# A change to a kernel

A Trainium2 kernel in raw Bass for eight cores. Each change is traced through the code before it is run; then its result is given, and at the end why.

## The inputs

From the reference program:

~~~python
D_MODEL = 1024
BATCH = 1
SEQ = 1024
DEPTH = 1
CHUNK = 64
PLE_DIM = 256
EPS = 1e-6
A_HEADS = 8
A_HEAD_DIM = 64
A_WIDTH = A_HEADS * A_HEAD_DIM
A_LOOKBACK = 8
A_BAND = A_LOOKBACK + 1
REL_CLIP = 128
N_REL = 2 * REL_CLIP + 1
B_HEADS = 4
B_KEY_DIM = 128
B_VAL_DIM = 128
B_QK_WIDTH = B_HEADS * B_KEY_DIM
B_V_WIDTH = B_HEADS * B_VAL_DIM
CONV_WIDTH = 4
B_CONV_CH = 2 * B_QK_WIDTH + B_V_WIDTH
D_FF = ((8 * D_MODEL // 3 + 255) // 256) * 256
N_BRANCH = 2
SPLIT_A = 3 * A_WIDTH
SPLIT_CONV = SPLIT_A + B_CONV_CH
SPLIT_Z = SPLIT_CONV + B_V_WIDTH
SPLIT_BETA = SPLIT_Z + B_HEADS
SPLIT_DECAY = SPLIT_BETA + B_HEADS
D_IN = SPLIT_DECAY + N_BRANCH * D_MODEL
kernel_name = "hybrid_chunked_attn_gated_deltanet_block"
_drawn_inputs = setup_inputs
def setup_inputs(seed: int = 0) -> dict:
    key = jax.random.key(seed)
    ks = jax.random.split(key, 24)
    f32 = jnp.float32
    def nrm(k, shape, scale):
        return jax.random.normal(k, shape, f32) * scale
    def gain(k, shape):
        return 1.0 + 0.1 * jax.random.normal(k, shape, f32)
    x = jax.random.normal(ks[0], (BATCH, SEQ, D_MODEL), f32)
    p = jax.random.normal(ks[1], (DEPTH, BATCH, SEQ, PLE_DIM), f32)
    g_mix = gain(ks[2], (DEPTH, D_MODEL))
    w_in = nrm(ks[3], (DEPTH, D_MODEL, D_IN), D_MODEL ** -0.5)
    conv_w = nrm(ks[4], (DEPTH, CONV_WIDTH, B_CONV_CH), CONV_WIDTH ** -0.5)
    a_log = jnp.log(jax.random.uniform(ks[5], (DEPTH, B_HEADS), f32, 1.0, 16.0))
    dt = jnp.exp(jax.random.uniform(ks[6], (DEPTH, B_HEADS), f32,
                                    np.log(1e-3), np.log(1e-1)))
    dt_bias = dt + jnp.log(-jnp.expm1(-dt))
    rel_bias = nrm(ks[7], (DEPTH, A_HEADS, N_REL), 0.1)
    w_onorm = gain(ks[8], (DEPTH, B_VAL_DIM))
    w_branch_a = nrm(ks[9], (DEPTH, A_WIDTH, D_MODEL), A_WIDTH ** -0.5)
    w_branch_b = nrm(ks[10], (DEPTH, B_V_WIDTH, D_MODEL), B_V_WIDTH ** -0.5)
    w_out = nrm(ks[11], (DEPTH, D_MODEL, D_MODEL), D_MODEL ** -0.5)
    g_ffn = gain(ks[12], (DEPTH, D_MODEL))
    w_gate_up = nrm(ks[13], (DEPTH, D_MODEL, 2 * D_FF), D_MODEL ** -0.5)
    w_down = nrm(ks[14], (DEPTH, D_FF, D_MODEL), D_FF ** -0.5)
    g_ple = gain(ks[15], (DEPTH, D_MODEL))
    w_ple_gate = nrm(ks[16], (DEPTH, D_MODEL, D_MODEL), D_MODEL ** -0.5)
    w_ple_proj = nrm(ks[17], (DEPTH, PLE_DIM, D_MODEL), PLE_DIM ** -0.5)
    g_final = gain(ks[18], (D_MODEL,))
    return {"x": x, "p": p, "g_mix": g_mix, "w_in": w_in, "conv_w": conv_w,
            "a_log": a_log, "dt_bias": dt_bias, "rel_bias": rel_bias, "w_onorm": w_onorm,
            "w_branch_a": w_branch_a, "w_branch_b": w_branch_b, "w_out": w_out,
            "g_ffn": g_ffn, "w_gate_up": w_gate_up, "w_down": w_down,
            "g_ple": g_ple, "w_ple_gate": w_ple_gate, "w_ple_proj": w_ple_proj,
            "g_final": g_final}
def setup_inputs(seed=0):
    import zlib
    import numpy as np
    out = dict(_drawn_inputs(seed))
    spreads = {}
    factors = {'rel_bias': 8.0, 'g_ple': 3.601}
    for name, (base, spread) in spreads.items():
        noise = np.random.default_rng([zlib.crc32(name.encode()), seed]).standard_normal(out[name].shape)
        drawn = base * np.exp(spread * noise) if base else spread * noise
        out[name] = __import__('jax').numpy.asarray(drawn.astype(out[name].dtype))
    for name, factor in factors.items():
        out[name] = (out[name] * factor).astype(out[name].dtype)
    return out
~~~

## The kernel

This version passes the check below. Parts that the changes do not touch are left out, as marked.

~~~python
# ... lines 1 to 3 stand in the diff
from contextlib import ExitStack
CORES, P, D = 8, 128, 1024
S = 1024
KT = D // P
HALF = KT // 2
TILES = S // P
OWN = S - P
A_HEADS, A_DIM, LOOKBACK, REL_CLIP, CHUNK = 8, 64, 8, 128, 64
PAIRS = A_HEADS // 2
# ... lines 13 to 16 left out
BANK = 512
B_HEADS, B_DIM, CONV = 4, 128, 4
# ... lines 19 to 21 left out
ROUNDS = TILES // 2
MATS = TILES * B_HEADS
# ... lines 24 to 28 left out
C_IDENT, C_ONES, C_CUM, C_MASK, C_ONORM, C_FOLD = 0, P, 2 * P, 3 * P, 4 * P, 5 * P
# ... lines 30 to 35 left out
N_PARAM = P_G8 + 8 * KT
THIRDS = ((0, OLD), (OLD, OLD + HALFW), (OLD + HALFW, S))
class Job:
    def __init__(self, kind, pieces, tokens=None, feature=None):
        self.kind, self.pieces, self.tokens, self.feature = kind, pieces, tokens, feature
# ... lines 41 to 66 left out
JOBS, N_EARLY = early_jobs()
Z_JOB = next(j for j, job in enumerate(JOBS) if job.kind == "z")
FIRST_MID = JOBS[Z_JOB].pieces[0][0]
# ... lines 70 to 96 left out
LATE, LATE_ORDER, N_BLOCKS = late_jobs(N_EARLY)
FIRST_LATE = LATE[("out", 0)].pieces[0][0]
N_WIDE = FIRST_MID
JOB_MARK, BLOCK_MARK, MARKED = {}, {}, set()
# ... lines 101 to 107 stand in the diff
    return LATE[name] if isinstance(name, tuple) else JOBS[name]
_last_use = {job_of(name).pieces[i][0]: (name, i) for name, i in _order}
# ... lines 110 to 119 left out
EARLY_RAW, WIDE_RAW, EARLY_W, MID_W, LATE_W = 2, 1 + TILES, 3, 4, 5
OLD_W = EARLY_W + MID_W + LATE_W
# ... lines 122 to 128 stand in the diff
for _n in range(N_WIDE + len(ONCE_AT), N_BLOCKS):
    RAW_SLOT.append(RAW + MORE_AT.index(_n) if _n in MORE_AT else _in_turn.pop(0))
    _in_turn.append(RAW_SLOT[_n])
def raw_slot(n):
    return RAW_SLOT[n]
# ... lines 134 to 149 left out
    last = before(w_slot, n)[0]
# ... lines 151 to 158 left out
RAW_BEFORE = [before(raw_slot, n) for n in range(N_BLOCKS)]
# ... lines 160 to 171 left out
def steps_of_pieces():
    steps = []
# ... lines 174 to 181 stand in the diff
            steps.append([(j, i) for i in range(KT)])
    gates = [(j, i) for j in range(Z_JOB + 1, len(JOBS)) for i in range(KT)]
# ... lines 184 to 189 left out
PIECES = steps_of_pieces()
ATTENTION0 = len(PIECES) - ATTENTION_SLOTS
ENDED = [[j for j, i in pieces if i == KT - 1] for pieces in PIECES]
# ... lines 193 to 203 left out
EMPTIED_BY_ACT = [job.kind in ("value", "z", "gate") for job in JOBS]
EMPTIED = [sum(1 for m in range(j + 1) if EMPTIED_BY_ACT[m] == EMPTIED_BY_ACT[j]) for j in range(len(JOBS))]
def end_of(j):
    return next((n for n, js in enumerate(ENDED) if j in js), -1)
# ... lines 208 to 212 left out
LEVELS0 = 37
RECURSION0 = LEVELS0 + 3
def stages():
    at = {}
    def put(step, name, n=0):
# ... lines 218 to 228 left out
    for h, step in enumerate(HEAD_STEPS):
# ... lines 230 to 240 left out
        step = TAPS_AT.get(f, end_of(j) + 1)
# ... lines 242 to 249 left out
    for step, count in SOLVES_AT.items():
# ... lines 251 to 269 left out
    last = c0 + 3 * (TILES - 1)
# ... lines 271 to 273 left out
    for n, step in enumerate((c0 + 10, c0 + 16, last + 3, ATTENTION0 - 1)):
# ... lines 275 to 298 left out
def raw_order():
    def freed(n):
# ... lines 301 to 307 stand in the diff
    return sorted(range(EARLY_RAW, first), key=lambda n: (freed(n), n)) + list(range(first, N_BLOCKS))
RAW_ORDER = raw_order()
def hybrid_block(nc, x_t, x_own, p_t, blocks, consts_d, params_d, gains_d, bias_d, out_d, gc_rows):
# ... lines 311 to 313 left out
    with ctx:
        BASE, K = 16512, 1024
        PAD = CONV - 1
        def at(name, shape, dt, offset):
            return nc.alloc_sbuf_tensor_at(name, shape, dt, offset=BASE + int(offset) + (64 if offset >= 104 * K else 0))
# ... lines 319 to 336 left out
        gcb = [at(f"gcb{n}", [P, TILES, P], f32, (114 + 4 * n) * K) for n in range(2)]
# ... lines 338 to 344 stand in the diff
        Tc = at("Tc", [P, MATS, SUB], f32, 114 * K)
        TTc = at("TTc", [P, MATS, SUB], f32, 203 * K)
# ... lines 347 to 352 left out
        R, w_, state, kept = four("R", 96), four("w_", 98), four("state", 22), four("kept", 102)
# ... lines 354 to 380 left out
        def tiny(name, n):
            off[0] += (n * 4 + 31) // 32 * 32
            return at(name, [P, n], f32, off[0] - (n * 4 + 31) // 32 * 32)
        params = tiny("params", N_PARAM)
        gates8 = tiny("gates8", TILES * 8)
# ... lines 386 to 391 stand in the diff
        ssx, ss_eps, ln_x, rstd_x = tiny("ssx", 8), tiny("ss_eps", 4), tiny("ln_x", 4), tiny("rstd_x", 4)
# ... lines 393 to 399 stand in the diff
        def w_part(n, a):
            s = w_slot(n)
            if s < EARLY_W:
                return w_early[s][a][:, :]
            if s < EARLY_W + MID_W:
                s -= EARLY_W
                return h_new[:, a, 2 * s:2 * s + 2, 0:BANK]
            if s == OLD_W:
                return w_old[a][:, :]
            return w_late[s - EARLY_W - MID_W][a][:, :]
# ... lines 410 to 412 left out
        def raw_block(n):
            r = raw[raw_slot(n)][:, :]
            return r.rearrange("p (k n) -> p k n", k=2) if EARLY_W <= w_slot(n) < EARLY_W + MID_W else r
        ident = consts[:, C_IDENT:C_IDENT + P]
# ... lines 417 to 426 left out
        pair_b = ctx.enter_context(nc.psum_tensor("pair_b", [P, 2 * BANK], f32))
        acc = [acc2[:, n * BANK:(n + 1) * BANK] for n in range(2)]
        one = [one2[:, n * BANK:(n + 1) * BANK] for n in range(2)]
# ... lines 430 to 434 left out
        tok_ps, kk_ps = by_head(one2[:, :]), by_head(pair_b[:, :])
        turn_ps, state_ps = by_head(one[0]), by_head(one[1])
# ... lines 437 to 439 left out
        n64_ps = u64_ps = blocks_of(pair_b[:, 0:BANK], 64)
        def sem(name):
# ... lines 442 to 451 stand in the diff
        bias_loaded = [sem(f"bias_loaded{n}") for n in range(A_HEADS // 2)]
        gc_stored = sem("gc_stored")
        hi_made, lo_made, multiplied, emptied_dve, emptied_act = sems(
            "hi_made lo_made multiplied emptied_dve emptied_act")
        h_hi_made, h_lo_made, sq_act, sq_added, sum_ready, rstd_made, rows_made, cols_ready, cols_read = sems(
            "h_hi_made h_lo_made sq_act sq_added sum_ready rstd_made rows_made cols_ready cols_read")
        wg_zeroed, wg_hi, wg_made, g8_ready = sems("wg_zeroed wg_hi wg_made g8_ready")
        rate_made, decay_in, decay_ln, g_made, gc_ready, gc_read, gct_ready, gct_made, gc_done, gdiff_made = sems(
            "rate_made decay_in decay_ln g_made gc_ready gc_read gct_ready gct_made gc_done gdiff_made")
        tap_made, conv_made, silu_made = sems("tap_made conv_made silu_made")
        tok_ready, kk_ready, squares_made, ss_made, r_made, cb_made, dec_made, kdec_made, aT_made, diag_made, ck_made = sems(
            "tok_ready kk_ready squares_made ss_made r_made cb_made dec_made kdec_made aT_made diag_made ck_made")
        tt_made, inv_made, spread_made, spread_pool, t64_made, n32_ready, ns32_made, u32_ready, t32_made, n64_ready, ns64_made, u64_ready, tt_final = sems(
            "tt_made inv_made spread_made spread_pool t64_made n32_ready ns32_made u32_ready t32_made n64_ready ns64_made u64_ready tt_final")
        v_ready, vtok_made, ks_ready, R_made, tr_ready, w_made, ds_ready, kept_made, state_made = sems(
            "v_ready vtok_made ks_ready R_made tr_ready w_made ds_ready kept_made state_made")
        kq_ready, q_made, pT_made, qs_ready, oq_made, gamq_made, o_made, o_inv_made, o_normed, yb_made = sems(
            "kq_ready q_made pT_made qs_ready oq_made gamq_made o_made o_inv_made o_normed yb_made")
        even_ready, sc_ready, sc_read, max_made, pr_made, prT_ready, prT_made, oa_ready, ya_made = sems(
            "even_ready sc_ready sc_read max_made pr_made prT_ready prT_made oa_ready ya_made")
        yT_ready, yT_hi, yT_lo, merged_made, mT_ready, mT_hi, mT_lo = sems(
            "yT_ready yT_hi yT_lo merged_made mT_ready mT_hi mT_lo")
        x_made, x_sq, xg_made, hT_ready, hT_hi, hT_lo, rstdx_made = sems(
            "x_made x_sq xg_made hT_ready hT_hi hT_lo rstdx_made")
        sil_made, hid_made, hidT_ready, hidT_hi, hidT_lo, p_hi, p_lo, sig_made, out_act, out_dve, merge_read, gate_made, z_made, quarter_ready = sems(
            "sil_made hid_made hidT_ready hidT_hi hidT_lo p_hi p_lo sig_made out_act out_dve merge_read gate_made z_made quarter_ready")
# ... lines 478 to 484 stand in the diff
        def make_lo(dve, n):
            dve.wait_ge(hi_made, n + 1)
            nc.vector.tensor_tensor(w_part(n, 1), raw_block(n), w_part(n, 0).bitcast(f32), ALU.subtract).then_inc(lo_made, 1)
        class Ahead:
            def __init__(self, make):
                self.make, self.next = make, 0
            def to(self, last):
                while self.next <= min(last, N_BLOCKS - 1):
                    self.make(self.next)
                    self.next += 1
# ... lines 495 to 498 left out
        def emptied(eng, j):
            eng.wait_ge(emptied_act if EMPTIED_BY_ACT[j] else emptied_dve, EMPTIED[j])
# ... lines 501 to 508 left out
        def half_of(c):
            return slice(c * BANK, (c + 1) * BANK)
        def col(a, t, h):
            return a[:, t * B_HEADS + h:t * B_HEADS + h + 1]
        def cols(a, t):
            return a[:, t * B_HEADS:(t + 1) * B_HEADS].unsqueeze(2).to_broadcast([P, B_HEADS, P])
        def of_head(a, h):
            return a[:, :].rearrange("p (t h) -> p h t", h=B_HEADS)[:, h, :]
# ... lines 517 to 522 left out
        def moved(buf, s):
            return buf[:, PAD - s:PAD - s + S].rearrange("p (t i) -> p t i", i=P)
        LOWER, UPPER = slice(0, 64), slice(64, P)
# ... lines 526 to 535 stand in the diff
                last = RAW_BEFORE[n][0]
                if n in MORE_AT:
                    s = MORE_AT.index(n)
                    if s == 5:
                        sp.wait_ge(yT_ready, 2)
# ... lines 541 to 547 stand in the diff
                        sp.wait_ge(spread_made, 1)
                        sp.wait_ge(spread_pool, ROUNDS - 1)
                    elif t == 0:
                        sp.wait_ge(tr_ready, 1)
                    else:
                        sp.wait_ge(R_made, t)
                    if t == TILES - 1:
                        sp.wait_ge(kq_ready, 1)
                else:
                    lo_wait(sp, last)
                sp.dma_start(raw[raw_slot(n)][:, :], blocks[n]).then_inc(raw_loaded[raw_slot(n)], 16)
            for c, made in ((0, out_act), (1, out_dve)):
                sp.wait_ge(made, 1)
                sp.dma_start(out_d[:, half_of(c)], out_sb[:, half_of(c)]).then_inc(out_stored, 16)
            sp.wait_ge(out_stored, 32)
        @block.gpsimd
        def _(pool):
            g = nc.gpsimd
            masks = consts_d[:, C_MASK:C_MASK + P].unsqueeze(1).to_broadcast([P, TILES, P])
# ... lines 567 to 575 stand in the diff
                        pool.wait_ge(rstd_made, 1)
                        load_mask(0)
# ... lines 578 to 609 left out
        def _(act):
# ... lines 611 to 618 left out
            ahead = Ahead(lambda n: make_hi(act, n))
            def square_sums(src, scratch, sums):
# ... lines 621 to 626 stand in the diff
            act.wait_ge(wg_zeroed, 1)
# ... lines 628 to 635 stand in the diff
                A(h_new[:, 0, k, :], x_sb[:, k, OLD:S], ACT.Copy, scale=gain).then_inc(h_hi_made, 1)
                if k not in SQUARES_BY_DVE:
# ... lines 638 to 642 left out
            A(rstd[:, :], rstd[:, :], ACT.Exp, scale=-0.5).then_inc(rstd_made, 1)
            def silu(f):
                act.wait_ge(conv_made, CONV_FEATURES.index(f) + 1)
# ... lines 646 to 648 left out
            def empty(j):
                job_done(act, j)
                c = JOBS[j].feature
                if JOBS[j].kind == "value":
                    A(va_tok[:, c, :], bank_of(j), ACT.Copy, scale=rstd_tok[:, 8 * c:8 * c + 1]).then_inc(emptied_act, 1)
                elif c == 0:
                    log_exp()
                    A(z_sb[:, :], bank_of(j), ACT.Copy, scale=rstd_tok[:, 32:33])
                    A(z_unit[:, :], bank_of(j), ACT.Exp, scale=neg_own[:, 0:1]).then_inc(emptied_act, 1)
                else:
                    A(gate_sb[:, half_of(c - 1)], bank_of(j), ACT.Copy, scale=rstd_tok[:, 32:33]
                      ).then_inc(emptied_act, 1)
            def ended_before(step):
                if step:
                    return ENDED[step - 1]
# ... lines 664 to 670 stand in the diff
                        emptied(act, CONV_JOBS[LAST_THIRD[n] - 1])
                        A(kvb[:, 0:5, n, :], moved(convin[n % 2], 0)[:, 0:5, :], ACT.Copy, scale=tap(n, CONV - 1)
# ... lines 673 to 686 left out
                        A(lb[:, :], sp_a[:, :], ACT.Ln, bias=1.0)
                        A(sp_b[:, :], sp_b[:, :], ACT.Ln, bias=1.0).then_inc(decay_ln, 1)
# ... lines 689 to 694 stand in the diff
                        A(g_end[:, :], one[1][:, MATS:2 * MATS], ACT.Exp).then_inc(gc_read, 1)
                    if name == "gc":
                        act.wait_ge(gct_ready, 1)
                        A(gc_t[:, :], pair_b[0:MATS, 0:P], ACT.Copy).then_inc(gct_made, 1)
                        act.wait_ge(gct_made, 1)
                        act.dma_start(gc_rows, gc_t[:, :]).then_inc(gc_stored, 16)
# ... lines 701 to 703 left out
                    if name == "tok":
                        act.wait_ge(tok_ready, n + 1)
                        A(squared[:, :, :], tok_ps, ACT.Square).then_inc(squares_made, 1)
                    if name == "norm":
# ... lines 708 to 712 left out
                        A(of_head(rinv, n), of_head(ln_ss, n), ACT.Exp, scale=0.5).then_inc(r_made, 1)
                    if name == "prep":
                        log_exp()
                        act.wait_ge(gcb_loaded[n % 2], 16 * (n // 2 + 1))
# ... lines 717 to 727 left out
                    if name == "diag" and n == B_HEADS - 1:
                        act.wait_ge(aT_made, B_HEADS)
                        for q in range(4):
                            last = A(Lc[quarter(q), n::B_HEADS, :], aT_all[quarter(q), n::B_HEADS, quarter(q)], ACT.Copy)
# ... lines 732 to 738 stand in the diff
                        A(Ns32[quarter(1), :, :], n32_ps[0][quarter(1), :, :], ACT.Copy)
                        A(Ns32[quarter(3), :, :], n32_ps[1][quarter(3), :, :], ACT.Copy).then_inc(ns32_made, 1)
# ... lines 741 to 746 left out
                    if name == "n64":
                        act.wait_ge(n64_ready, n + 1)
                        A(Ns64[UPPER, :, :], n64_ps[UPPER, :, :], ACT.Copy).then_inc(ns64_made, 1)
                    if name == "u64":
                        act.wait_ge(u64_ready, n + 1)
                        A(aT_all[LOWER, mats(n), UPPER], u64_ps[LOWER, :, :], ACT.Copy).then_inc(tt_final, 1)
# ... lines 753 to 757 left out
                    if name == "tr" and 1 <= n < TILES - 1:
                        act.wait_ge(state_made, n)
                        for h in range(B_HEADS):
                            last = A(kept[:, h, :], state[:, h, :], ACT.Copy, scale=col(g_end, n, h))
                        last.then_inc(kept_made, 1)
# ... lines 763 to 769 stand in the diff
                        A(rq[:, :], ln_q[:, :], ACT.Exp, scale=-0.5).then_inc(q_made, 1)
                    if name == "qs":
# ... lines 772 to 775 left out
                        last.then_inc(oq_made, 1)
                    if name == "bias":
# ... lines 778 to 783 stand in the diff
                        act.wait_ge(o_made, 1)
                        log_exp()
                        square_sums(o_sb, oq, sso)
# ... lines 787 to 798 stand in the diff
                if u < A_HEADS:
# ... lines 800 to 804 left out
                if u == A_HEADS - 1:
                    act.wait_ge(yT_ready, 1)
                    A(yT[1][0][:, :, :], by_head(pair_a[:, half_of(1)]), ACT.Copy).then_inc(yT_hi, 1)
                if 1 <= u <= A_HEADS:
# ... lines 809 to 811 left out
                    A(prT[1 - u % 2][:, :], pair_b[:, 0:WINDOW], ACT.Copy).then_inc(prT_made, 1)
                if u == 2:
                    A(z_unit[:, :], z_unit[:, :], ACT.Ln, bias=1.0)
                    act.drain()
                    A(z_unit[:, :], z_unit[:, :], ACT.Exp, scale=-1.0).then_inc(z_made, 1)
# ... lines 817 to 919 left out
            A(rstd_x[:, 2:3], ln_x[:, 2:3], ACT.Exp, scale=-0.5).then_inc(rstdx_made, 1)
            act.drain()
            act.wait_ge(xg_made, 5)
            A(out_sb[:, half_of(0)], xg[:, half_of(0)], ACT.Copy, scale=rstd_x[:, 2:3]).then_inc(out_act, 1)
        @block.vector
        def _(dve):
            V = nc.vector
            TTs, STT, TS = V.tensor_tensor, V.scalar_tensor_tensor, V.tensor_scalar
            ahead = Ahead(lambda n: make_lo(dve, n))
            V.memset(wg[:, :, :].bitcast(f32), 0.0).then_inc(wg_zeroed, 1)
            V.memset(first_ones[:, :], 1.0)
            dve.wait_ge(params_loaded, 16)
# ... lines 932 to 934 left out
            def add_squares(n):
                a, b, by_act = SQUARE_SUMS[n]
# ... lines 937 to 944 stand in the diff
                    ).then_inc(h_lo_made, 1)
# ... lines 946 to 969 left out
            def empty(j):
                job, f = JOBS[j], JOBS[j].feature
                job_done(dve, j)
                src, norm = bank_of(j)[:, :job.width], rstd[:, job.tokens[0]:job.tokens[1]]
                if job.kind == "conv":
                    buf = convin[f % 2]
                    TTs(buf[:, PAD + job.tokens[0]:PAD + job.tokens[1]], src, norm, ALU.mult).then_inc(emptied_dve, 1)
                elif job.kind == "key":
                    TTs(ka[:, f, window(job.tokens)], src, norm, ALU.mult).then_inc(emptied_dve, 1)
                else:
                    more = bank_of(j)[:, job.width:2 * job.width]
                    if job.kind == "conv_q":
                        f -= FEATS
                        dst = cq[:, :]
                        dve.drain()
                    else:
                        dst = qa[:, f, :]
                    V.tensor_copy(dst, more)
                    dve.drain()
                    TTs(dst, src, dst, ALU.add).then_inc(emptied_dve, 1)
                    if job.kind == "query":
                        dve.drain()
                        TTs(dst, dst, norm, ALU.mult)
# ... lines 993 to 1005 left out
            def biased(h):
                dve.wait_ge(sc_ready, h // 2 + 1)
                dve.wait_ge(bias_loaded[h // 2], 16)
                if h >= 2:
                    dve.wait_ge(pr_made, h - 1)
                STT(sc[h % 2][:, :], four_banks[:, SCORES_AT[h % 2]:SCORES_AT[h % 2] + WINDOW], A_DIM ** -0.5, bias[:, h, :], ALU.mult, ALU.add
                    ).then_inc(sc_read, 1)
                dve.drain()
                V.tensor_reduce(nmax[:, h % 2:h % 2 + 1], sc[h % 2][:, :], AX.X, ALU.max, negate=True).then_inc(max_made, 1)
# ... lines 1015 to 1017 left out
            for step in range(ATTENTION0):
                if step < RECURSION0:
                    ahead.to(weights_by(step - 1))
                for name, n in STAGES[step]:
# ... lines 1022 to 1045 left out
                    if name == "ends":
                        dve.wait_ge(gc_read, 3)
                        TTs(gdiff[:, :], one[1][:, MATS:2 * MATS], gc_sb[:, :], ALU.subtract).then_inc(gdiff_made, 1)
# ... lines 1049 to 1051 left out
                    if name == "ss":
                        dve.wait_ge(squares_made, n + 1)
                        V.tensor_reduce(of_head(ss, n), squared[:, :, :], AX.X, ALU.add).then_inc(ss_made, 1)
                    if name == "kdec":
                        dve.wait_ge(gc_done, 1)
                        dve.wait_ge(r_made, n + 1)
                        TTs(of_head(c_b, n), of_head(lb, n), of_head(ln_ss, n), ALU.subtract).then_inc(cb_made, 1)
                        TTs(of_head(c_w, n), of_head(beta, n), of_head(rk, n), ALU.mult)
                        last = TTs(of_head(c_k, n), of_head(kds, n), of_head(rk, n), ALU.mult)
                        if n == B_HEADS - 1:
# ... lines 1062 to 1068 stand in the diff
                        dve.wait_ge(kk_ready, n + 1)
                        TTs(aT_all[:, n::B_HEADS, :], kk_ps, gcb[n % 2][:, :, :], ALU.mult).then_inc(aT_made, 1)
# ... lines 1071 to 1107 left out
                    if name == "pq":
# ... lines 1109 to 1115 left out
                        TTs(gam_q[:, :], gam[:, (TILES - 1) * B_HEADS:], rq[:, :], ALU.mult).then_inc(gamq_made, 1)
# ... lines 1117 to 1121 left out
                    if name == "onorm":
                        dve.wait_ge(o_inv_made, 1)
                        for h in range(B_HEADS):
                            last = STT(o_sb[:, h, :], o_sb[:, h, :], ro[:, h:h + 1], onorm, ALU.mult, ALU.mult)
# ... lines 1126 to 1131 stand in the diff
                ahead.to(weights_by(step - 1))
                for j in ENDED[step]:
                    if not EMPTIED_BY_ACT[j]:
                        empty(j)
            def gated_b(c):
                job_done(dve, ("branch_b", c))
# ... lines 1138 to 1144 stand in the diff
                if u >= 2:
                    v = u - 2
# ... lines 1147 to 1238 left out
            TTs(xg[:, half_of(0)], x_res[:, half_of(0)], gains[2][:, half_of(0)], ALU.mult).then_inc(xg_made, 1)
            for q in range(2):
# ... lines 1241 to 1243 left out
                TTs(xg[:, cols_of], x_res[:, cols_of], gains[2][:, cols_of], ALU.mult).then_inc(xg_made, 1)
# ... lines 1245 to 1248 left out
        def _(pe):
            mm, tr = nc.tensor.matmul, nc.tensor.transpose
# ... lines 1251 to 1254 left out
            FIRST_LO = PASSES[1:]
            def piece(j, i, passes=PASSES):
# ... lines 1257 to 1263 stand in the diff
                if first and j == VALUE_JOBS[1]:
                    pe.wait_ge(kdec_made, B_HEADS)
# ... lines 1266 to 1285 left out
            def gates(k, a):
                first, end = k + a == 0, k == KT - 1 and a == 1
                mm(one2[:, 0:OLD], wg[:, k, :], h_old[a][:, k, :], start=first, stop=False)
                mm(one2[:, OLD:BANK], wg[:, k, :], h_new[:, a, k, 0:BANK - OLD], start=False, stop=end)
                return mm(one2[:, BANK:S], wg[:, k, :], h_new[:, a, k, BANK - OLD:], start=first, stop=end)
            for k in range(KT):
# ... lines 1292 to 1297 stand in the diff
                    mm(bank_of(j)[:, :JOBS[j].width], w, h, start=(k == 0), stop=False)
# ... lines 1299 to 1311 left out
            def heads(out, left, right, ready):
                for h in range(B_HEADS):
                    last = mm(out[:, h, :], left(h), right(h), start=True, stop=True)
                last.then_inc(ready, 1)
# ... lines 1316 to 1335 left out
            for step in range(ATTENTION0):
                for place, (name, n) in enumerate(STAGES[step]):
                    if name == "cols":
                        pe.wait_ge(consts_loaded, 16)
# ... lines 1340 to 1345 left out
                    if name == "cum":
                        pe.wait_ge(g_made, 1)
                        mm(one[1][:, 0:MATS], cum, g_log[:, :], start=True, stop=True)
# ... lines 1349 to 1355 stand in the diff
                            pe.wait_ge(kdec_made, n)
# ... lines 1357 to 1426 left out
                    if name == "tr":
                        pe.wait_ge(tt_final, n // 2 + 1)
# ... lines 1429 to 1431 left out
                        else:
                            pe.wait_ge(vtok_made, 1)
                            emptied(pe, VALUE_JOBS[-1])
                            heads(state_ps, lambda h: aT_all[:, h, :], lambda h: kvb[:, 0, h, :], tr_ready)
# ... lines 1436 to 1442 stand in the diff
                    if name == "kq":
                        pe.wait_ge(silu_made, len(CONV_FEATURES))
                        pe.wait_ge(tt_final, ROUNDS)
# ... lines 1446 to 1457 left out
            def stream(name, x, out, start=0, end=None, begins=True, ends=True):
                pieces = LATE[name].pieces
# ... lines 1460 to 1563 left out
            pieces = LATE[("ple", 1)].pieces
# ... lines 1565 to 1600 left out
def kernel(**inputs):
# ... lines 1602 to 1623 left out
    blocks = np.concatenate([x.reshape(-1, P, 2 * BANK) for x in parts]).astype(f, copy=False)
# ... lines 1625 to 1627 left out
    params = np.zeros((P, N_PARAM), f)
# ... lines 1629 to 1657 left out
    aps.append(nc.dram_tensor("gc_rows", (TILES * B_HEADS, P), mybir.dt.float32, kind="Internal").ap())
# ... lines 1659 to 1661 left out
~~~

## The check

Each version is built for the chip and then run in the instruction-level simulator with its race detector on. The run must end, and the outputs must be finite and agree with the reference within bounds. A version can fail by a data race, a semaphore race, a deadlock, NaN or inf, wrong values, a read of memory that it has not written, or a refusal by the build. The simulator fills memory that was never written with NaN and refuses most reads of bytes that still belong to an earlier tile. The race detector takes semaphore waits and drains, with what follows from them, as order. Queue order serves between TensorE's matmuls and transposes, except in the row-tile case below; on another engine it does not order a compute instruction's write after an earlier compute instruction's read, whatever the distance. It also counts as data races, when nothing orders them, two engines on one PSUM bank and 32-partition quadrant, reads included; two matmuls from different row tiles of one tiling mode into one bank and quadrant; and two Pool instructions in which different Q7 cores both read or both write the same 16 partitions, the cores being counted from each operand's start partition. A wait on an engine's compute instruction covers its earlier compute instructions. Most reads of SBUF or PSUM bytes last written under another tensor's name are refused, padding included.

## Change 1, to the kernel above

~~~diff
--- before.py
+++ after.py
@@ -1,3 +1,4 @@
+import itertools
 import numpy as np
 import concourse.bass as bass
 from concourse import mybir
@@ -101,7 +102,8 @@
 _count = 0
 VALUE_JOBS = [j for j, job in enumerate(JOBS) if job.kind == "value"]
 _order = [(j, i) for j in range(VALUE_JOBS[0]) for i in range(KT)]
-_order += [(j, i) for i in range(KT) for j in VALUE_JOBS]
+VALUE_ORDER = [(j, i) for i in range(KT - 2) for j in VALUE_JOBS] + [(j, i) for j in VALUE_JOBS for i in (KT - 2, KT - 1)]
+_order += VALUE_ORDER
 _order += [(j, i) for j in range(VALUE_JOBS[-1] + 1, len(JOBS)) for i in range(KT)]
 _order += [(name, i) for name, start, end in LATE_ORDER for i in range(start, end)]
 def job_of(name):
@@ -122,7 +124,8 @@
 FIRST_OLD = 2 * B_HEADS
 RAW = EARLY_RAW + WIDE_RAW
 MORE_AT = tuple(FIRST_LATE + n for n in (4,5,6,9,10,16))
-ONCE_AT = (N_WIDE, N_WIDE + 1)
+ONCE_AT = tuple(range(N_WIDE, N_WIDE + 6))
+IN_LEVELS = 3
 ONCE = RAW + len(MORE_AT)
 RAW_SLOT = [n % EARLY_RAW for n in range(N_WIDE)] + [ONCE + s for s in range(len(ONCE_AT))]
 _in_turn = [(EARLY_RAW + s) % RAW for s in range(RAW)]
@@ -174,8 +177,8 @@
     for j in range(FIRST_JOBS, Z_JOB + 1):
         if JOBS[j].kind == "value":
             if j == VALUE_JOBS[0]:
-                for i in range(KT):
-                    steps += [[(v, i) for v in VALUE_JOBS[:2]], [(v, i) for v in VALUE_JOBS[2:]]]
+                ends = list(itertools.accumulate([2, 3] * (KT - 2) + [3, 3, 2, 2]))
+                steps += [VALUE_ORDER[a:b] for a, b in zip([0] + ends, ends)]
         elif JOBS[j].kind in ("key", "z"):
             steps += [[(j, i) for i in range(HALF)], [(j, i) for i in range(HALF, KT)]]
         else:
@@ -301,7 +304,8 @@
         if n < N_WIDE:
             return next(s for s in range(len(PIECES)) if weights_by(s - 1) >= n - EARLY_RAW)
         if n in ONCE_AT:
-            return LEVELS0 + 9
+            i = ONCE_AT.index(n) - IN_LEVELS
+            return LEVELS0 + 9 if i < 0 else RECURSION0 + 3 * (2 * i + 1) + 3
         t = raw_slot(n) - EARLY_RAW - 1
         return LEVELS0 + 8 if t < 0 else RECURSION0 + 3 * t + (0 if t else 2)
     first = N_WIDE + WIDE_RAW + len(ONCE_AT)
@@ -338,7 +342,7 @@
         dec7 = at("dec7", [P, B_HEADS, P], f32, 122 * K)
         squared = at("squared", [P, TILES, P], f32, 124 * K)
         aT_all = at("aT_all", [P, MATS, P], f32, 128 * K)
-        kdec_all = at("kdec_all", [P, B_HEADS, TILES, P], f32, 144 * K)
+        kdec_all = at("kdec_all", [P, TILES, B_HEADS, P], f32, 144 * K)
         Lc = at("Lc", [P, MATS, SUB], f32, 203 * K)
         Y = at("Y", [P, SUB, SUB], f32, 118 * K)
         solved = at("solved", [P, 256], f32, 124 * K)
@@ -386,6 +390,7 @@
         (sp_a, sp_b, beta, g_log, neg_gc, gam, ngam, kds, g_end, gdiff, gc_sb, lb, c_b, c_w, c_k, ss, ln_ss, rk, rinv
          ) = (tiny(n, MATS) for n in
               "sp_a sp_b beta g_log neg_gc gam ngam kds g_end gdiff gc_sb lb c_b c_w c_k ss ln_ss rk rinv".split())
+        gc_by_head = tiny("gc_by_head", MATS)
         rate, ssq, ln_q, rq, gam_q, sso, ln_o, ro = (tiny(n, 4) for n in "rate ssq ln_q rq gam_q sso ln_o ro".split())
         nmax, row_sum, r_sum = tiny("nmax", 2), tiny("row_sum", 4), tiny("r_sum", 2)
         rstd_tok, neg_own = tiny("rstd_tok", 40), tiny("neg_own", 8)
@@ -393,7 +398,7 @@
         assert off[0] <= 171 * K
         raw = [at(f"raw{s}", [P, 1024], f32, (171 + 4 * s) * K) for s in range(EARLY_RAW)]
         raw += [at(f"raw{EARLY_RAW + s}", [P, 1024], f32, (60 + 4 * s if s else 203) * K) for s in range(WIDE_RAW)]
-        raw += [at(f"raw{RAW + s}", [P, 1024], f32, o * K) for s, o in enumerate((128, 132, 136, 8, 12, 124, 114, 118))]
+        raw += [at(f"raw{RAW + s}", [P, 1024], f32, o * K) for s, o in enumerate((128, 132, 136, 8, 12, 124, 114, 118, 124, 144, 148, 152))]
         w_early = [[at(f"w{s}_{n}", [P, 1024], f32r, (179 + 8 * s + 4 * n) * K) for n in range(2)] for s in range(EARLY_W)]
         w_old = [at(f"wo{n}", [P, 1024], f32r, 4 * n * K) for n in range(2)]
         w_late = [[at(f"wl{s}_{n}", [P, 1024], f32r, (24 + 20 * n + 4 * s) * K) for n in range(2)] for s in range(LATE_W)]
@@ -442,10 +447,11 @@
             return ctx.enter_context(nc.semaphore(name))
         def sems(names):
             return [sem(n) for n in names.split()]
-        params_loaded, consts_loaded, own_loaded, p_loaded, out_stored = sems(
-            "params_loaded consts_loaded own_loaded p_loaded out_stored")
+        params_loaded, half_loaded, half_made, consts_loaded, own_loaded, p_loaded, out_stored = sems(
+            "params_loaded half_loaded half_made consts_loaded own_loaded p_loaded out_stored")
         x_loaded = [sem(f"x_loaded{k}") for k in range(KT)]
-        raw_loaded = [sem(f"raw_loaded{s}") for s in range(RAW + len(MORE_AT) + len(ONCE_AT))]
+        raw_loaded = [sem(f"raw_loaded{s}") for s in range(RAW + len(MORE_AT))]
+        raw_loaded += raw_loaded[RAW:RAW + len(ONCE_AT)]
         mask_loaded = [sem(f"mask_loaded{s}") for s in range(2)]
         gain_loaded = [sem(f"gain_loaded{n}") for n in range(3)]
         gcb_loaded = [sem(f"gcb_loaded{s}") for s in range(2)]
@@ -478,7 +484,7 @@
         def lo_wait(eng, n):
             eng.wait_ge(lo_made, n + 1)
         def make_hi(act, n):
-            act.wait_ge(raw_loaded[raw_slot(n)], 16 * (RAW_BEFORE[n][1] + 1))
+            act.wait_ge(raw_loaded[raw_slot(n)], 16 * (RAW_BEFORE[n][1] + (2 if RAW <= raw_slot(n) < ONCE else 1)))
             if W_BEFORE[n] is not None:
                 act.wait_ge(multiplied, mark_before(n))
             nc.scalar.activation(w_part(n, 0), raw_block(n), ACT.Copy).then_inc(hi_made, 1)
@@ -526,10 +532,11 @@
         block = ctx.enter_context(nc.Block())
         @block.sync
         def _(sp):
-            sp.dma_start(params[:, :], params_d).then_inc(params_loaded, 16)
-            sp.dma_start(raw[0][:, :], blocks[0]).then_inc(raw_loaded[0], 16)
+            sp.dma_start(raw[0][:, half_of(0)], blocks[0][:, half_of(0)]).then_inc(half_loaded, 16)
             for k in range(KT):
                 sp.dma_start(x_sb[:, k, :], x_t[k]).then_inc(x_loaded[k], 16)
+                if k == 0:
+                    sp.dma_start(raw[0][:, half_of(1)], blocks[0][:, half_of(1)]).then_inc(raw_loaded[0], 16)
             sp.dma_start(raw[1][:, :], blocks[1]).then_inc(raw_loaded[1], 16)
             sp.dma_start(consts[:, :], consts_d).then_inc(consts_loaded, 16)
             for n in RAW_ORDER:
@@ -541,7 +548,11 @@
                     else:
                         sp.wait_ge(sc_read, (4, 4, 5, A_HEADS, A_HEADS)[s])
                 elif n in ONCE_AT:
-                    sp.wait_ge(tt_final, ROUNDS)
+                    i = ONCE_AT.index(n) - IN_LEVELS
+                    if i < 0:
+                        sp.wait_ge(tt_final, ROUNDS)
+                    else:
+                        sp.wait_ge(ds_ready, 2 * i + 2)
                 elif last is None:
                     t = raw_slot(n) - EARLY_RAW - 1
                     if t < 0:
@@ -567,9 +578,9 @@
             def load_mask(h):
                 pool.dma_start(gcb[h % 2][:, :, :], masks).then_inc(mask_loaded[h % 2], 16)
             def add_gc(h):
-                src = gc_rows.rearrange("(t h) i -> h t i", h=B_HEADS)[h].unsqueeze(0).to_broadcast([P, TILES, P])
+                src = gc_rows.rearrange("(h t) i -> h (t i)", h=B_HEADS)[h].unsqueeze(0).to_broadcast([P, S])
                 pool.wait_ge(mask_loaded[h % 2], 16 * (h // 2 + 1))
-                pool.dma_start(gcb[h % 2][:, :, :], src, accum_op=ALU.add).then_inc(gcb_loaded[h % 2], 16)
+                pool.dma_start(gcb[h % 2][:, :, :].rearrange("p t i -> p (t i)"), src, accum_op=ALU.add).then_inc(gcb_loaded[h % 2], 16)
             for step in range(ATTENTION0):
                 for name, n in STAGES[step]:
                     if name == "gc":
@@ -621,6 +632,7 @@
                 for h in range(B_HEADS):
                     A(scratch[:, h, :], src[:, h, :], ACT.Square, accum_out=sums[:, h:h + 1])
                 act.drain()
+            act.dma_start(params[:, :], params_d).then_inc(params_loaded, 16)
             log_exp()
             act.wait_ge(params_loaded, 16)
             A(rate[:, :], params[:, P_ALOG:P_ALOG + B_HEADS], ACT.Exp).then_inc(rate_made, 1)
@@ -628,8 +640,13 @@
             A(wg[:, :, 0:8], params[:, P_G8:].rearrange("p (k c) -> p k c", c=8), ACT.Copy).then_inc(wg_hi, 1)
             def square(k):
                 A(sq[k][:, :], x_sb[:, k, :], ACT.Square).then_inc(sq_act, 1)
-            ahead.to(0)
+            act.wait_ge(half_loaded, 16)
+            A(w_part(0, 0)[:, half_of(0)], raw_block(0)[:, half_of(0)], ACT.Copy).then_inc(half_made, 1)
             for k in range(KT):
+                if k == 2:
+                    act.wait_ge(raw_loaded[0], 16)
+                    A(w_part(0, 0)[:, half_of(1)], raw_block(0)[:, half_of(1)], ACT.Copy).then_inc(hi_made, 1)
+                    ahead.next = 1
                 act.wait_ge(x_loaded[k], 16)
                 gain = params[:, P_GMIX + k:P_GMIX + k + 1]
                 A(h_old[0][:, k, :], x_sb[:, k, 0:OLD], ACT.Copy, scale=gain).then_inc(h_hi_made, 1)
@@ -664,7 +681,7 @@
                 return range(FIRST_JOBS)
             for step in range(ATTENTION0):
                 for j in ended_before(step):
-                    if j in VALUE_JOBS[:3]:
+                    if j == VALUE_JOBS[3]:
                         empty(j)
                 for name, n in STAGES[step]:
                     if name == "tap":
@@ -689,6 +706,8 @@
                     if name == "cum":
                         log_exp()
                         act.wait_ge(gc_ready, 1)
+                        A(gc_by_head[:, :].rearrange("p (h t) -> p t h", h=B_HEADS),
+                          one[1][:, 0:MATS].rearrange("p (t h) -> p t h", h=B_HEADS), ACT.Copy)
                         A(gc_sb[:, :], one[1][:, 0:MATS], ACT.Copy).then_inc(gc_read, 1)
                         A(neg_gc[:, :], one[1][:, 0:MATS], ACT.Copy, scale=-1.0)
                         A(gam[:, :], one[1][:, 0:MATS], ACT.Exp).then_inc(gc_read, 1)
@@ -732,7 +751,7 @@
                         last.then_inc(diag_made, 1)
                         act.wait_ge(ck_made, 1)
                         for t in range(TILES):
-                            last = A(kdec_all[:, n, t, :], tok_ps[:, t, :], ACT.Copy, scale=col(c_k, t, n))
+                            last = A(kdec_all[:, t, n, :], tok_ps[:, t, :], ACT.Copy, scale=col(c_k, t, n))
                         last.then_inc(kdec_made, 1)
                     if name == "n32":
                         act.wait_ge(n32_ready, n + 1)
@@ -763,7 +782,7 @@
                     if name == "kq":
                         act.wait_ge(kq_ready, 1)
                         log_exp()
-                        lo_wait(act, ONCE_AT[-1])
+                        lo_wait(act, ONCE_AT[1])
                         square_sums(q_ps, oq, ssq)
                         A(ln_q[:, :], ssq[:, :], ACT.Ln, bias=eps_col)
                         act.drain()
@@ -778,6 +797,7 @@
                         act.wait_ge(tr_ready, (3, 5, TILES, TILES)[n])
                         if n == A_HEADS // 2 - 1:
                             act.wait_ge(ds_ready, TILES - 1)
+                            lo_wait(act, ONCE_AT[IN_LEVELS])
                         two = slice(2 * n, 2 * n + 2)
                         act.dma_start(bias[:, two, :], bias_d[:, two, :]).then_inc(bias_loaded[n], 16)
                     if name == "osum":
@@ -787,12 +807,15 @@
                         A(ln_o[:, :], sso[:, :], ACT.Ln, bias=eps_col, scale=1.0 / B_DIM)
                         act.drain()
                         A(ro[:, :], ln_o[:, :], ACT.Exp, scale=-0.5).then_inc(o_inv_made, 1)
+                for j in ENDED[step]:
+                    if j in VALUE_JOBS[:3]:
+                        empty(j)
                 ahead.to(weights_by(step))
                 for j in ended_before(step - 2) if step > 1 else ():
                     if JOBS[j].kind == "conv_q":
                         silu(JOBS[j].feature)
                 for j in ended_before(step):
-                    if EMPTIED_BY_ACT[j] and j not in VALUE_JOBS[:3]:
+                    if EMPTIED_BY_ACT[j] and j not in VALUE_JOBS[:4]:
                         empty(j)
             log_exp()
             for u in range(ATTENTION_SLOTS):
@@ -937,8 +960,15 @@
                 dve.drain()
                 dve.wait_ge(sq_act, by_act)
                 TTs(sq[a][:, :], sq[a][:, :], sq[b][:, :], ALU.add).then_inc(sq_added, 1)
-            ahead.to(0)
+            dve.wait_ge(half_made, 1)
+            TTs(w_part(0, 1)[:, half_of(0)], raw_block(0)[:, half_of(0)], w_part(0, 0)[:, half_of(0)].bitcast(f32), ALU.subtract
+                ).then_inc(half_made, 1)
             for k in range(KT):
+                if k == 2:
+                    dve.wait_ge(hi_made, 1)
+                    TTs(w_part(0, 1)[:, half_of(1)], raw_block(0)[:, half_of(1)], w_part(0, 0)[:, half_of(1)].bitcast(f32),
+                        ALU.subtract).then_inc(lo_made, 1)
+                    ahead.next = 1
                 gain = params[:, P_GMIX + k:P_GMIX + k + 1]
                 dve.wait_ge(h_hi_made, 2 * k + 1)
                 STT(h_old[1][:, k, :], x_sb[:, k, 0:OLD], gain, h_old[0][:, k, :].bitcast(f32), ALU.mult, ALU.subtract
@@ -1062,7 +1092,7 @@
                             last.then_inc(ck_made, 1)
                             continue
                         dve.drain()
-                        TTs(kdec_all[:, n, :, :], tok_ps, of_head(c_k, n).unsqueeze(2).to_broadcast([P, TILES, P]), ALU.mult
+                        TTs(kdec_all[:, :, n, :], tok_ps, of_head(c_k, n).unsqueeze(2).to_broadcast([P, TILES, P]), ALU.mult
                             ).then_inc(kdec_made, 1)
                     if name == "prep":
                         dve.wait_ge(dec_made, n + 1)
@@ -1126,6 +1156,7 @@
                         last.then_inc(o_normed, 1)
                     if name == "score":
                         biased(0)
+                        biased(1)
                 for j in ENDED[step - 1] if step else ():
                     if JOBS[j].kind == "conv_q":
                         finish_query(j)
@@ -1138,7 +1169,7 @@
                 dve.wait_ge(gate_made, c + 1)
                 TTs(prod[c][:, :], acc[c][:, :], gate_sb[:, half_of(2 + c)], ALU.mult).then_inc(merge_read, 1)
             for u in range(ATTENTION_SLOTS):
-                if u + 1 < A_HEADS:
+                if 2 <= u + 1 < A_HEADS:
                     biased(u + 1)
                 if u == ATTENTION_SLOTS - 1:
                     gated_b(0)
@@ -1257,7 +1288,12 @@
                 job = JOBS[j]
                 n, part, k = job.pieces[i]
                 first, end = i == 0, i == len(job.pieces) - 1
-                if first or job.pieces[i - 1][0] != n:
+                if n == 0:
+                    if i == 0:
+                        pe.wait_ge(half_made, 2)
+                    if i == HALF:
+                        lo_wait(pe, 0)
+                elif first or job.pieces[i - 1][0] != n:
                     lo_wait(pe, n)
                 if first and ON_BANK_BEFORE[j] is not None:
                     emptied(pe, ON_BANK_BEFORE[j])
@@ -1292,6 +1328,8 @@
                 for j in range(FIRST_JOBS):
                     w = w_part(0, 0)[:, k * P:(k + 1) * P]
                     if k == 0:
+                        pe.wait_ge(half_made, 1)
+                    if k == HALF:
                         pe.wait_ge(hi_made, 1)
                     pe.wait_ge(h_hi_made, 2 * k + (1 if j == 0 else 2))
                     h = h_old[0][:, k, :] if j == 0 else h_new[:, 0, k, window(JOBS[j].tokens)]
@@ -1349,7 +1387,7 @@
                         mm(one[1][:, MATS:2 * MATS], ones, g_log[:, :], start=True, stop=True).then_inc(gc_ready, 1)
                     if name == "gc":
                         pe.wait_ge(gc_read, 1)
-                        tr(pair_b[0:MATS, 0:P], gc_sb[:, :], ident).then_inc(gct_ready, 1)
+                        tr(pair_b[0:MATS, 0:P], gc_by_head[:, :], ident).then_inc(gct_ready, 1)
                     if name == "tok":
                         pe.wait_ge(silu_made, n + 1)
                         if n:
@@ -1436,7 +1474,7 @@
                     if name == "ds":
                         pe.wait_ge(w_made, n + 1)
                         if n < TILES - 1:
-                            heads(state_ps, lambda h: kdec_all[:, h, n, :], lambda h: w_[:, h, :], ds_ready)
+                            heads(state_ps, lambda h: kdec_all[:, n, h, :], lambda h: w_[:, h, :], ds_ready)
                         else:
                             pe.wait_ge(pT_made, 1)
                             heads(state_ps, lambda h: pT[:, h, :], lambda h: w_[:, h, :], ds_ready)
~~~

### Trace

**Step 1. The hunks in order.**
- `itertools` is imported. `VALUE_ORDER` replaces the interleaved value order, with pieces 6 and 7 of each value job adjacent.
- `ONCE_AT` grows from 2 to 6 blocks, with `IN_LEVELS = 3`.
- `steps_of_pieces` cuts `VALUE_ORDER` into steps. `raw_order` gets a new `freed` for blocks 3 to 5.
- `kdec_all` goes from [h, t] to [t, h]. `gc_by_head` is new (tiny, 32 floats).
- Raw slots are added at 124, 144, 148 and 152 K.
- `half_loaded` and `half_made` are new. ONCE slots share the semaphores of MORE slots, and `make_hi` waits one load more on MORE slots.
- Block 0 is loaded and split in halves (SP, ACT, DVE, PE). The params DMA moves to ACT.
- SP waits `ds_ready` for the kdec slots.
- `gc_rows` is laid out (h t), with a flat accumulate DMA.
- Value emptying on ACT moves. The `kq` and `bias` waits change. `biased(1)` moves to "score".

**Step 2. Value order.** Does the cut cover the list? `tiny("rstd_tok", 40)` with `8 * c`, and column 32 for the own tile, gives five value jobs. `VALUE_ORDER` has 6·5 + 5·2 = 40 entries. `[2, 3] * 6` sums to 30 and `[3, 3, 2, 2]` to 10, so there are 16 steps as before. The last four steps are v0:6, v0:7, v1:6; then v1:7, v2:6, v2:7; then v3:6, v3:7; then v4:6, v4:7. `_order` uses the same list, so marks follow issue order. Pieces 6 and 7 of all jobs come after every piece 5, so a block's last use stays v4's in both lists.

**Step 3. Emptying order.** `EMPTIED` numbers jobs in the order v0 to v4, then z. Call the final value steps a to d. ACT empties v0 at the end of a, v1 and v2 at the end of b, v3 at the start of d (`ENDED[step - 1]`), and v4 at the end of d+1, since `VALUE_JOBS[:4]` excludes only the first four. The counts match. Can the same-step wait for v0 to v2 lock? ACT's stage work of that step is already issued. DVE makes low parts to `weights_by(step - 1)`, whose high parts ACT made a step earlier. The body of `weights_by` is left out; its printed uses fit step s needing only those blocks.

**Step 4. Halves of block 0.** ACT waits `half_loaded` 16, writes columns 0:512 and sets `half_made` to 1. DVE waits 1, writes the low half and sets it to 2. The second increment follows a wait on the first, so each value has one maker. At k = 2 ACT waits `raw_loaded[0]` 16, writes 512:1024 and sets `hi_made` to 1; DVE follows with `lo_made` 1.

PE at k = 0 waits `half_made` 1 and reads columns k·128. At k = 4 (`HALF`) it waits `hi_made` 1 and reads from 512. In `piece`, i = 0 waits `half_made` 2 and i = 4 waits `lo_made` 1. Block 0 holds eight 128-column pieces, so no read precedes its half.

Reloading slot 0 waits `lo_made` 1, which covers the earlier DVE half and, through `hi_made`, both ACT reads. `ahead.next = 1` prevents a second pass. The k-loop lines between are partly left out.

**Step 5. Params on ACT.** `act.dma_start(params...)` precedes ACT's own `params_loaded` wait, and DVE waits that semaphore too. ACT is a legal DMA issuer. No wait stands before it, so no cycle forms.

**Step 6. Row layout of gc.** The new ACT copy views `gc_by_head` as "(h t) -> t h" and the PSUM input as (t h): [128, 8, 4] on both sides. It stands just before the `gc_sb` copy, whose `gc_read` increment covers it; PE waits `gc_read` 1, then transposes. PSUM row h·8+t holds gc of (t, h). The DRAM view "(h t) i -> h (t i)" picks 1024 contiguous floats, and the flat `gcb` view has the same 1024 in t, i order. The values agree. The accumulate DMA stays on the GpSimd queue, the only one permitted by the Trainium skill's DMA page, and names each destination element once, after the mask's completion. The tiny area grows by 128 bytes; its start is left out, so no total is formed.

**Step 7. kdec layout.** DVE writes `[:, :, n, :]`, ACT writes `[:, t, n, :]`, and PE reads `[:, n, h, :]` with n the tile. Each tile takes 2 KiB: tiles 0 and 1 lie at 144 to 148 K, 2 and 3 at 148 to 152, 4 and 5 at 152 to 156. For i = 0, 1, 2 SP waits `ds_ready` 2, 4, 6, which is exactly after the second tile of each pair has been read. `heads` increments once per tile. These waits order the DMA writes after PE's reads.

**Step 8. Shared load semaphores.** Six ONCE slots pair with six MORE slots. The ONCE load brings 16 and the MORE load 32; `make_hi` waits 16 for ONCE and 16·(0+2) for MORE. Can a MORE load fill an ONCE wait? The printed MORE DMA waits need `sc_read` at least 4, or `yT_ready` 2. `sc_read` 4 is DVE's `biased(3)`, in attention slot 2, after DVE's low parts of z and, by block order, the first gate's first blocks. Each such low part waited `hi_made`, hence ACT's wait. On SP the ONCE loads stand earlier through the sort. The exact step of the first gate is left out.

**Step 9. Overlaps of the new slots.** The first three ONCE blocks wait `tt_final` at `ROUNDS`, after `Tc`, `Y`, `solved` and `squared` are finished. `kq` now waits the second ONCE block, the same one as before, so the 114 to 122 K overlap keeps its guard.

The 124 K slot is new. What else is written there during attention? MORE slot 5 at 124 K waits `yT_ready` 2, which suggests a transposed branch output. If so, that is written after z or after attention matmuls, and PE's z pieces wait `lo_made` of these blocks. Those declarations are left out.

The bias load n = 3 gains `lo_wait` on the block at 144 K. By the MORE waits (4, 4, 5), bias seems to span 128 to 148 K, so the guard fits. It waits on the last z block, whose high part ACT makes earlier.

**Step 10. Load order.** With `RECURSION0` = 40 the frees are 46 for blocks 0 to 3, 52 for block 4 and 58 for block 5. Wide slots run 42, 43, 45, 46, 49 and on to 61. The `sorted` list keeps SP from standing on a later event first. Would ACT demand block 4 before `ds_ready` 4? The gate steps are left out, so a cycle is possible but not shown. Previously the last tile slot, freed near 61, served a block only five after block 5, so gates run late.

**Step 11. `biased(1)` in "score".** It waits `sc_ready` 1 and `bias_loaded[0]`, as `biased(0)` does; `pr_made` is needed only from h = 2. It writes `sc[1]` and `nmax[1]`. The loop starts at u+1 = 2, so head 1 is done once and `sc_read` counts stay in head order.

**Step 12. Weighing.** No fault is shown by the printed lines. The riskiest accesses are the DMA writes into `kdec_all`, ordered by `sp.wait_ge(ds_ready, 2 * i + 2)`. What remains open is a late gate load causing a deadlock, or an unseen user of 124 or 148 to 156 K causing a race. The forecast is a pass.

Verdict before the run: it passes the check (chance of passing: 69 in 100).

### Result

The version passed the check. It also gave the right result on a Trainium2 chip.

## Why change 1 passed

A near version failed with a data race:

~~~text
RaceCondition: Single-core race (core 0)
READ(raw11_189) without proper synchronization with prior op WRITE(raw11_189) that updates raw_loaded11 to 48, but this READ only waited on raw_loaded11 >= 32. The prior op is SDMA packets on HWDGE queue of SP (qSPDynamicHW) engines 0,1,2,3,4,5,6,7,8,9,10,11,12,13,14,15 (#83 on engine 0).
Prior Instruction I-379 :  SP DMACopy wait:S[lo_made]>=57 out=[dt.float32@raw11_189_set:[[1024, 128], [1, 1024]]] in=[dt.float32@blocks_set+9568256:[[1024, 128], [1, 1024]]] queue=qSPDynamicHW mode=Copy oob_is_err=True cce_op=AluOpType.bypass single_packet=False ant_dge_precooked=True  update:S[raw_loaded11]+=16
[cut]
~~~

From that version to this one (the hunks that bear on the fault; 11 others are left out):

~~~diff
--- before.py
+++ after.py
@@ -484,5 +485,5 @@
             eng.wait_ge(lo_made, n + 1)
         def make_hi(act, n):
-            act.wait_ge(raw_loaded[raw_slot(n)], 16 * (RAW_BEFORE[n][1] + (2 if n in MORE_AT else 1)))
+            act.wait_ge(raw_loaded[raw_slot(n)], 16 * (RAW_BEFORE[n][1] + (2 if RAW <= raw_slot(n) < ONCE else 1)))
             if W_BEFORE[n] is not None:
                 act.wait_ge(multiplied, mark_before(n))
~~~

The change most easily breaks in the load counts of the shared semaphores. `raw_loaded += raw_loaded[RAW:RAW + len(ONCE_AT)]` makes slot 17 (ONCE) count on slot 11's semaphore (`RAW` = 2 + 9 = 11). Slot 11 is loaded more than once, because `_in_turn.append(RAW_SLOT[_n])` also puts MORE slots back into rotation. `raw_loaded11` therefore goes to 16 with the ONCE block, 32 with the MORE block, and 48 with a later block reusing slot 11.

For that later block `RAW_BEFORE[n][1]` is 1. The near version added 2 only `if n in MORE_AT`, so it waited 16·(1+1) = 32, which the MORE load already meets. The message shows this: the write takes `raw_loaded11` to 48, but the read waited for 32. I-379's source offset 9568256 is 73·131072, so block 73; its `lo_made` >= 57 is the `lo_wait(sp, last)` branch, with last = 56. The unnamed read is likely `make_hi` on ACT.

This version tests the slot, `RAW <= raw_slot(n) < ONCE`, giving 16·(1+2) = 48. The deciding rule comes from the code's counts and the message: a reader that relies on the load's semaphore must wait, itself or through another engine's wait, for the value its own load produces.

The trace in hindsight. The forecast was right. Step 8 came closest: it counted 16 for ONCE and 32 for MORE, but stopped at `16·(0+2)` and never followed a later block into slot 11, where 16·(1+2) = 48 is needed. So the near version's fault was not tested.

Step 7's `ds_ready` 2, 4, 6 and step 10's 46, 52, 58 recount correctly.

Steps 3, 8, 9 and 10 rested partly on left-out lines; step 9 guessed the span of bias. The result settles step 10's deadlock doubt and, for the check, the doubts about users of 124 K and 148 to 156 K.

To carry over. When two buffers come to share one load semaphore, recount the wait for every load of each buffer, later reuse through a slot rotation included, and not only for the first load.
